# A change to a kernel

A Trainium2 kernel in raw Bass. Each change is traced through the code before it is run; then its result is given, and at the end why.

## The inputs

From the reference program:

~~~python
D_MODEL = 1024
BATCH = 1
SEQ = 1024
DEPTH = 1
N_META = 16
EPS = 1e-6
N_BRANCH = 4
POOL_WINDOWS = (2, 4, 8, 16)
POOL_GROUP = 64
POOL_W = POOL_GROUP * 4
MLA_HEADS = 8
QK_NOPE = 64
QK_ROPE = 32
V_DIM = 64
Q_RANK = 256
KV_RANK = 128
ROPE_THETA = 10000.0
MLA_W = MLA_HEADS * V_DIM
Q_BLOCK = 128
CONF_W = 256
CONF_K = 31
SC_W = 256
SC_K = 3
IN_SPLITS = (POOL_W, POOL_W,
             Q_RANK, KV_RANK, QK_ROPE, MLA_W,
             2 * CONF_W, CONF_W,
             3 * SC_W, SC_W,
             N_BRANCH * D_MODEL)
IN_W = sum(IN_SPLITS)
N_MEM = 256
D_MIX = D_MODEL
ML_HEADS = 4
ML_DH = D_MIX // 2 // ML_HEADS
ML_W = ML_HEADS * ML_DH
ML_CHUNK = 64
CONV_W = 4
FX_HEADS = 8
FX_DH = (D_MIX - ML_W) // FX_HEADS
FX_W = FX_HEADS * FX_DH
X_HEADS = 4
X_DH = D_MODEL // X_HEADS
D_FF = 4 * D_MODEL
IN_SIZES = (2 * ML_W, ML_W, ML_W, ML_HEADS, ML_HEADS, FX_W, FX_W, FX_W, FX_HEADS)
IN_COLS = 4 * ML_W + 2 * ML_HEADS + 3 * FX_W + FX_HEADS
def setup_inputs(seed=0):
    out = dict(first_inputs(seed))
    for name, value in second_inputs(seed + 1).items():
        if name != "x":
            out[name + "_2"] = value
    return out
def setup_inputs(seed=0):
    import zlib
    import numpy as np
    out = dict(_drawn_inputs(seed))
    spreads = {}
    factors = {'gate_bias': 8.0,
     'q_norm_g': 8.0,
     'kv_norm_g': 8.0,
     'conf_dw_b': 4.3,
     'conf_ln_g': 2.965,
     'conf_ln_b': 7.571,
     'ml_conv_b_2': 8.0,
     'ml_b_i_2': 64.0,
     'ml_b_f_2': 42.072,
     'fx_b_f_2': 34.928,
     'ln_x_2': 6.886,
     'ln_mem_2': 4.911}
    for name, (base, spread) in spreads.items():
        noise = np.random.default_rng([zlib.crc32(name.encode()), seed]).standard_normal(out[name].shape)
        drawn = base * np.exp(spread * noise) if base else spread * noise
        out[name] = __import__('jax').numpy.asarray(drawn.astype(out[name].dtype))
    for name, factor in factors.items():
        out[name] = (out[name] * factor).astype(out[name].dtype)
    return out
~~~

## The kernel

This version passes the check below. Parts that the changes do not touch are left out, as marked.

~~~python
from contextlib import ExitStack, contextmanager
import numpy as np
import concourse.bass as bass
from concourse import mybir
F32 = mybir.dt.float32
F32R = mybir.dt.float32r
ALU = mybir.AluOpType
ACT = mybir.ActivationFunctionType
AX = mybir.AxisListType
ds = bass.ds
P = 128
D = 1024
KT = D // P
S = 1024
ST = S // P
META = 16
L = META + S
A_PITCH = S + 64
HB = 512
# ... lines 20 to 94 left out
def ml_width(s):
    tb, sb = ML_STEPS[s]
    first = max(sb * P, tb * HB)
    return first, (tb + 1) * HB - first
# ... lines 99 to 188 left out
        n0 = self.n
# ... lines 190 to 193 left out
def block_kernel(nc, x_d, meta_d, units_d, blocks_d, vecs_d, grows_d, consts_d, rope_d, poolw_d, mem_d, out_d):
# ... lines 195 to 207 left out
    with ctx:
# ... lines 209 to 214 left out
        A_hi = sb("A_hi", [P, KT, A_PITCH], F32R)[:, :, A_PITCH - L:A_PITCH]
        A_lo = sb("A_lo", [P, KT, A_PITCH], F32R)[:, :, A_PITCH - L:A_PITCH]
        w_base = nc.sbuf_base
        w_raw = sb("w_raw", [P, 2, 1024])
        w_hi = sb("w_hi", [P, 2, 1024], F32R)
        w_lo = sb("w_lo", [P, 2, 1024], F32R)
# ... lines 221 to 253 left out
        cq_hi = ar("cq_hi", 32768, [P, 2, S], F32R)
        cq_lo = ar("cq_lo", 40960, [P, 2, S], F32R)
        ckv_hi = ar("ckv_hi", 49152, [P, L], F32R)
        ckv_lo = ar("ckv_lo", 53312, [P, L], F32R)
        rope = ar("rope", 57472, [P, L])
        mx_k = ar("mx_k", 61696, [P, 2, S + 64])[:, :, 64 - META:S + 64]
        mx_p = ar("mx_p", 70400, [P, 2912])
        mx_vs = ar("mx_vs", 82176, [P, 2, 10, P], F32R)
        mx_o = ar("mx_o", 92416, [P, S])
# ... lines 263 to 270 left out
        cq_raw = ar("cq_raw", 61632, [P, 2, S])
        ckv_raw = ar("ckv_raw", 70848, [P, L])
        cq_sq = ar("cq_sq", 0, [P, 2, S])
        ckv_sq = ar("ckv_sq", 8192, [P, L])
        diag = ar("diag", 12352, [P, ST, P])
        diag_meta = ar("diag_meta", 16448, [P, META])
        zc = ar("zc", 33024, [P, 2, 30 + L])
        c_gate = ar("c_gate", 41600, [P, 2, L])
# ... lines 279 to 286 left out
        sc_c = ar("sc_c", 0, [P, 2, L])
        sc_u = ar("sc_u", 8320, [P, 2, L])
# ... lines 289 to 292 left out
        pv = ar("pv", 0, [P, 2, L])
        win_a = ar("win_a", 8320, [P, L])
        win_b = ar("win_b", 12480, [P, L])
# ... lines 296 to 348 left out
        A_raw = nc.alloc_sbuf_tensor_at("A_lo_raw", [P, KT, A_PITCH], F32, offset=a_lo_base)[:, :, A_PITCH - L:A_PITCH]
        A_high = nc.alloc_sbuf_tensor_at("A_hi_raw", [P, KT, A_PITCH], F32, offset=a_base)[:, :, A_PITCH - L:A_PITCH]
# ... lines 351 to 379 left out
        ps = ctx.enter_context(nc.psum_tensor("ps", [P, 8, HB], F32))
        def pair(k):
            return ps[:, 2 * k:2 * k + 2, :]
        def quad(k):
            return ps[:, 4 * k:4 * k + 4, 0:L // 4]
# ... lines 385 to 387 left out
        w_hi_ready, w_lo_ready, unit_done = sem("w_hi_ready"), sem("w_lo_ready"), sem("unit_done")
        settled = sem("settled")
        act_chain, dve_chain = sem("act_chain"), sem("dve_chain")
        consts_in, meta_in, late_in, x_in = sem("consts_in"), sem("meta_in"), sem("late_in"), [sem(f"x_in{c}") for c in range(4)]
# ... lines 392 to 397 left out
        st_sq, st_col, st_std, st_diag, st_bc, cq_f, cq_h, cq_l = (sem(f"cq_{k}") for k in
            ("sq", "col", "std", "diag", "bc", "f", "h", "l"))
        kr_ready = sem("kr_ready")
        mx = {k: sem(f"mx_{k}") for k in ("fd", "zeros", "q", "k", "meta", "v", "sc", "nm", "p", "t", "ph", "pl", "vh", "vl", "ml", "pv", "o",
# ... lines 402 to 419 left out
        ml = {k: sem(f"ml_{k}") for k in ("negm", "fd", "z", "conv", "qh", "ql", "sc", "mask", "decay", "pT", "num", "h1", "sq",
                                          "ss", "std", "h2", "hT", "out")}
        xa = {k: sem(f"xa_{k}") for k in ("k", "fd", "hi", "lo", "sc", "nm", "p", "pn", "t", "th", "tl", "o", "out")}
# ... lines 423 to 439 left out
        def _(sp):
# ... lines 441 to 443 left out
            def fx_loads():
# ... lines 445 to 466 left out
                def next_load(n):
                    sp.wait_ge(w_lo_ready, n - 1)
# ... lines 469 to 501 left out
            def mx_loads():
                n0 = FIRST["mla_heads"]
                def next_load(n):
                    sp.wait_ge(w_lo_ready, n - 1)
# ... lines 506 to 520 left out
            def gb_first_loads(n0, units, pool_in):
# ... lines 522 to 532 left out
                for u in range(units):
                    sp.wait_ge(w_lo_ready, n0 + u - 1)
# ... lines 535 to 589 left out
            for name, iterations, widths in SEGMENTS:
# ... lines 591 to 595 left out
                elif name == "conf_in":
                    for n in range(n0 + 4, n0 + 6):
                        sp.wait_ge(w_lo_ready, n - 1)
# ... lines 599 to 601 left out
                elif name == "w_o":
                    gb_loads()
                    for u in range(8):
                        sp.wait_ge(w_lo_ready, n0 + u - 1)
# ... lines 606 to 608 left out
                elif name == "w_out":
                    for n in range(n0 + 2, n0 + 8):
                        sp.wait_ge(w_lo_ready, n - 1)
# ... lines 612 to 616 left out
                elif iterations == 1:
                    for u, width in enumerate(widths):
                        if n0 + u >= 2:
                            sp.wait_ge(w_lo_ready, n0 + u - 1)
                        load(n0 + u, (n0 + u) % 2, width)
                else:
                    with sp.Fori(0, iterations) as i:
                        for u, width in enumerate(widths):
                            sp.wait_ge(w_lo_ready, i * len(widths) + (n0 + u - 1))
# ... lines 626 to 638 left out
            sp.wait_ge(w_lo_ready, UNITS)
# ... lines 640 to 690 left out
        def _(pool):
            def low(n, slot):
                pool.wait_ge(w_hi_ready, n + 1)
                nc.gpsimd.tensor_tensor(w_lo[:, slot, :], w_raw[:, slot, :], w_hi[:, slot, :].bitcast(F32),
                                        ALU.subtract).then_inc(w_lo_ready, 1)
# ... lines 696 to 704 left out
            def low_held(n, e_hi, e_lo, count):
                for u in range(count):
                    pool.wait_ge(w_hi_ready, n + u + 1)
                    nc.gpsimd.tensor_tensor(e_lo[:, u, :], w_raw[:, (n + u) % 2, :], e_hi[:, u, :].bitcast(F32),
                                            ALU.subtract).then_inc(w_lo_ready, 1)
# ... lines 710 to 751 left out
            first = FIRST["sc_in"]
            lows(n0 + 10, first + 2)
# ... lines 754 to 756 left out
            low(first + 2, first % 2)
            token_sum(2)
            token_sum(3)
            low(first + 3, (first + 1) % 2)
            token_sum(4)
            token_low(0)
            low(first + 4, first % 2)
            token_sum(5)
            token_low(1)
            low(first + 5, (first + 1) % 2)
            token_sum(6)
            token_sum(7)
            low(first + 6, first % 2)
            token_sum(8)
            token_sum(9)
            low(first + 7, (first + 1) % 2)
            token_low(2)
            low(first + 8, first % 2)
            token_low(3)
            lows(first + 9, first + 12)
            lows(first + 12, a)
# ... lines 778 to 789 left out
            def normalised(h, lows_done):
# ... lines 791 to 793 left out
                pool.wait_ge(w_lo_ready, lows_done)
# ... lines 795 to 868 left out
        def _(pe):
            def passes(outs, slot, off, kts, m, hi, lo, step=P, first=True, final=True):
                last = None
                for j, k in enumerate(kts):
                    o = off + j * step
                    for q, (w, v) in enumerate(((w_hi, hi), (w_hi, lo), (w_lo, hi))):
                        for out, cols in outs:
                            last = nc.tensor.matmul(out, w[:, slot, o:o + m], v[:, k, cols] if k is not None else v[:, cols],
                                                    start=(first and j == 0 and q == 0),
                                                    stop=(final and j == len(kts) - 1 and q == 2))
                return last
            def halves(k, rows=slice(0, P), off=META):
                return [(ps[rows, 2 * k, :], slice(off, off + HB)), (ps[rows, 2 * k + 1, :], slice(off + HB, off + S))]
            def unit(n, slot, k):
                pe.wait_ge(w_lo_ready, n + 1)
                passes(halves(k), slot, 0, range(KT), P, A_hi, A_lo).then_inc(unit_done, 1)
            def unit_meta(n, slot, k):
                pe.wait_ge(w_lo_ready, n + 1)
                q = L // 4
                passes([(ps[:, 4 * k + c, 0:q], slice(c * q, (c + 1) * q)) for c in range(4)], slot, 0, range(KT), P,
# ... lines 889 to 908 left out
            def lead_in(c0, n0, units, pairs=(0, 1), half=1):
                cols = slice(META + half * HB, META + (half + 1) * HB)
                def work(o):
# ... lines 912 to 914 left out
                    for u in range(units):
                        if o == 4:
                            pe.wait_ge(w_lo_ready, n0 + u + 1)
                        for k in range(2 * (o - 4), 2 * (o - 4) + 2):
                            for q, (w, v) in enumerate(((w_hi, A_hi), (w_hi, A_lo), (w_lo, A_hi))):
# ... lines 920 to 922 left out
            def lead_out(name, n0, units, pairs=(0, 1), half=0):
                pe.wait_ge(s_norm["lo"], NORM_END[name])
                for u in range(units):
                    passes(halves(pairs[u])[half:half + 1], (n0 + u) % 2, 0, range(KT), P, A_hi, A_lo).then_inc(unit_done, 1)
            def sweep_unit(n, slot, kp, hi, lo, off, tiles=TILES, free=None, signal=True, bank=0, low=None):
                pe.wait_ge(w_lo_ready, n + 1)
                last = None
                for o, t in enumerate(tiles):
# ... lines 931 to 936 left out
                    for j, q in parts:
                        k, (v, w) = 2 * kp + j, ((hi, w_hi), (hi, w_lo), (lo, w_hi))[q]
# ... lines 939 to 945 left out
            def sweep_tiles(n, e_hi, e_lo, hi, lo, off, free, then=None, two=False):
                held = [(e_hi, e_lo, kp) for kp in range(4)]
                if two:
                    held[2:] = [(w_hi, w_lo, n % 2), (w_hi, w_lo, (n + 1) % 2)]
                for o, t in enumerate(TILES):
                    free(o)
                    tok = slice(off + t * P, off + (t + 1) * P)
                    for kp, (wh, wl, slot) in enumerate(held):
                        if o == 0:
                            pe.wait_ge(w_lo_ready, n + kp + 1)
# ... lines 956 to 961 left out
                            last.then_inc(unit_done, 1)
                    if o + 1 < ST:
                        last.then_inc(bank_done, 1)
                    if then is not None:
                        then(o)
            pe.wait_ge(consts_in, 32)
            pe.wait_ge(s_norm["xn"], 1)
            for j in range(KT):
                last = nc.tensor.transpose(ps[:, 4, j * META:(j + 1) * META], pre_t[1][0:META, 0, j * P:(j + 1) * P],
                                           ident[0:META, 0:META])
            last.then_inc(s_norm["tr"], 1)
            n0 = FIRST["mla_in"]
            lead = lead_in(1, n0, 2, (2, 3), half=0)
            for t in range(ST):
                pe.wait_ge(s_norm["xn"], t + 2)
                if t >= 2:
                    pe.wait_ge(s_norm["lo"], t)
                transposes(lambda j: pre_t[1][:, (t + 1) % 2, j * P:(j + 1) * P],
                           lambda j: ps[:, 2 * (t % 2) + j // 4, (j % 4) * P:(j % 4 + 1) * P], KT).then_inc(s_norm["tr"], 1)
                lead(t)
            lead_out("pre", n0, 2, (2, 3), half=1)
            unit_meta(n0 + 2, n0 % 2, 0)
            pe.wait_ge(st_sq, 1)
            for b in range(ST):
                for t in range(2):
                    last = nc.tensor.matmul(ps[:, 5, 32 + b:33 + b], cq_sq[:, t, b * P:(b + 1) * P], ones[:, 0:1],
                                            start=(t == 0), stop=(t == 1))
            last.then_inc(st_col, 1)
            pe.wait_ge(w_lo_ready, n0 + 4)
            outs = halves(3)
            slot = (n0 + 3) % 2
            passes(outs, slot, 0, range(0, 4), P, A_hi, A_lo, final=False)
            pe.wait_ge(in_evac, 3)
            pe.wait_ge(st_diag, 1)
# ... lines 996 to 1008 stand in the diff
                pe.wait_ge(w_lo_ready, n + 1)
                last = passes([(ps[:, bank, :], slice(hb * HB, hb * HB + HB))], n % 2, 256 * e, range(2), P, cq_hi, cq_lo)
                last.then_inc(*((unit_done, 1) if e and hb else (mx["fd"], 1)))
            pe.wait_ge(st_diag, 2)
            for hb in range(2):
                nc.tensor.matmul(ps[:, hb, :], ones, diag[:, 4 * hb:4 * hb + 4, :], start=True, stop=True)
            nc.tensor.matmul(ps[:, 5, 64:64 + META], ones[0:META, :], diag_meta[0:META, :], start=True, stop=True).then_inc(st_bc, 1)
            def mx_key(h, bank):
                n, e = n0 + 2 * (h // 2), h % 2
                pe.wait_ge(w_lo_ready, n + 1)
                for hb in (1, 0):
                    o, cols = 512 + 128 * e + 64 * (1 - hb), slice(META + hb * HB, META + hb * HB + HB)
                    for x, (w, v) in enumerate(((w_hi, ckv_hi), (w_hi, ckv_lo), (w_lo, ckv_hi))):
                        last = nc.tensor.matmul(ps[:, bank, :], w[:, n % 2, o:o + P], v[:, cols], start=(hb == 1 and x == 0),
                                                stop=(hb == 0 and x == 2))
                last.then_inc(mx["fd"], 1)
            def mx_value(i, hb, bank):
                n = n0 + 2 * i
                pe.wait_ge(w_lo_ready, n + 1)
                for b in range(4):
                    cols = slice(META + (4 * hb + b) * P, META + (4 * hb + b + 1) * P)
                    for x, (v, w) in enumerate(((ckv_hi, w_hi), (ckv_hi, w_lo), (ckv_lo, w_hi))):
                        last = nc.tensor.matmul(ps[:, bank, b * P:(b + 1) * P], v[:, cols], w[:, n % 2, 832:960],
                                                start=(x == 0), stop=(x == 2))
                last.then_inc(mx["fd"], 1)
            def mx_gate(i, hb, part):
                n = n0 + 2 * i + 1
                if part == 0:
                    pe.wait_ge(w_lo_ready, n + 1)
                cols = slice(META + hb * HB, META + hb * HB + HB)
                for x in range(12 * part, 12 * part + 12):
                    k = x // 3
                    w, v = ((w_hi, A_hi), (w_hi, A_lo), (w_lo, A_hi))[x % 3]
                    last = nc.tensor.matmul(ps[:, 7, :], w[:, n % 2, k * P:(k + 1) * P], v[:, k, cols], start=(x == 0), stop=(x == 23))
                if part:
                    last.then_inc(*((unit_done, 1) if hb else (mx["fd"], 1)))
            def mx_fill(h, s):
                i, none = h // 2, lambda: None
                def key():
                    mx_key(h + 1, 1)
                def query(hb, bank, ready=None):
                    def work():
                        if ready is not None:
                            pe.wait_ge(*ready)
                        mx_query(h + 1, hb, bank)
# ... lines 1054 to 1076 left out
            def mx_scores(h, s):
# ... lines 1078 to 1086 left out
                for ab in range(2):
# ... lines 1088 to 1099 left out
                    for at_, c, w in parts:
                        x, y = max(at_, d), min(at_ + w, d + P)
                        last = nc.tensor.matmul(flat[:, at_:at_ + w], mx_q[:, e, qs], mx_k[:, e, c:c + w], start=True, stop=x >= y)
                        if x < y:
                            last = nc.tensor.matmul(flat[:, x:y], mx_ident[:, :], mx_future[:, x - d:y - d], start=False, stop=True)
                    if ab == 0 and j == 3:
                        last = nc.tensor.matmul(ps[:, 1, 400:400 + META], mx_q[:, e, (qb + 1) * P:(qb + 2) * P], mx_k[:, e, 0:META],
# ... lines 1107 to 1118 left out
                        pe.wait_ge(mx["pl"], g - 1)
                    at_ = [base + 2 * c * P, base + n + 48 + 2 * c * P]
                    at_ += [at_[0] + P, at_[1] + P] if c < j else [at_[1] + P, base + n]
                    for x, o in enumerate(at_):
                        last = nc.tensor.transpose(ps[:, 4 + g % 2, x * P:(x + 1) * P], mx_p[:, o:o + P], ident)
                    last.then_inc(mx["t"], 1)
            def mx_row_turn(h):
                g, e = MX_CHUNKS * h + 10, h % 2
                pe.wait_ge(mx["pl"], g - 1)
                pe.wait_ge(mx["inv"], h + 1)
                nc.tensor.transpose(ps[0:ST, 4 + g % 2, 0:P], stat[:, 16 + 8 * e:24 + 8 * e], ident).then_inc(mx["t"], 1)
            def mx_values(h, s):
                k, e, j = 4 * h + s, h % 2, MX_J[s]
                pe.wait_ge(mx["pl"], MX_CHUNKS * h + MX_FIRST[s] + j + 1)
                if s == 0:
                    pe.wait_ge(mx["vl"], h + 1)
                    pe.wait_ge(mx["ml"], 2 * h + 2)
                if k == 0:
                    pe.wait_ge(mx["meta"], 2)
                if k >= 1:
                    pe.wait_ge(mx["o"], k)
                r0 = (k % 2) * 256
                whole = [(kb, t) for kb in range(2 * j + 1) for t in (mx_th, mx_tl)]
                for x, (kb, t) in enumerate(whole[:1] + [(kb, t) for kb in ("own", "meta_a", "meta_b") for t in (mx_th, mx_tl)] + whole[1:]):
                    end = MX_T_AT[j] + j
                    if kb == "own":
                        v, w, out = mx_vs[:, e, 2 * j + 1, :], t[:, end, 256:384], ps[:, 6, r0 + P:r0 + 256]
                    elif kb == "meta_a":
                        v, w, out = mx_vs[:, e, 8, :], t[:, end, 384:512], ps[:, 6, r0:r0 + P]
                    elif kb == "meta_b":
                        v, w, out = mx_vs[:, e, 9, :], t[:, end, 384:512], ps[:, 6, r0 + P:r0 + 256]
                    else:
                        cols = slice((kb % 2) * 256, (kb % 2) * 256 + 256)
                        v, w, out = mx_vs[:, e, kb, :], t[:, MX_T_AT[j] + kb // 2, cols], ps[:, 6, r0:r0 + 256]
# ... lines 1153 to 1163 stand in the diff
                for x, (v, w) in enumerate(((ckv_hi, w_hi), (ckv_hi, w_lo), (ckv_lo, w_hi))):
                    nc.tensor.matmul(ps[0:64, 1, h * META:(h + 1) * META], w[:, slot, h * 64:(h + 1) * 64], v[:, 0:META],
                                     start=(x == 0), stop=(x == 2))
            for x, (v, w) in enumerate(((ckv_hi, w_hi), (ckv_hi, w_lo), (ckv_lo, w_hi))):
                last = nc.tensor.matmul(ps[0:META, 6, :], v[:, 0:META], w[:, slot, HB:2 * HB], start=(x == 0), stop=(x == 2))
            last.then_inc(unit_done, 1)
            mx_value(0, 0, 4)
            mx_value(0, 1, 5)
            mx_scores(0, 0)
            mx_query(1, 0, 7)
            for h in range(HEADS):
                for s in range(4):
                    j = MX_J[s]
                    behind_scores, at_end = mx_fill(h, s)
                    mx_turn(h, s, range(0, min(2, j + 1)))
                    if s < 3:
                        mx_scores(h, s + 1)
                    elif h + 1 < HEADS:
                        mx_scores(h + 1, 0)
                    if j >= 2:
                        mx_turn(h, s, (2,))
                    behind_scores()
                    if s or h:
                        mx_values(*((h, s - 1) if s else (h - 1, 3)))
                    if j >= 3:
                        mx_turn(h, s, (3,))
                    if s == 3:
                        mx_row_turn(h)
                    at_end()
            mx_values(7, 3)
            pe.wait_ge(mx["sil"], 8)
            pe.wait_ge(mx["pl"], MX_CHUNKS * HEADS)
            n0 = FIRST["conf_in"]
            for u in range(6):
# ... lines 1198 to 1206 left out
            def gates(b, kts, hi, lo, after_first=None, before_product=None, banks=None):
                n0 = FIRST[f"gates_{b}"]
                def four_tiles(i):
                    for h in range(2):
# ... lines 1211 to 1217 left out
                        pe.wait_ge(w_lo_ready, i * 6 + (n0 + u + 1))
# ... lines 1219 to 1222 left out
                        for e in range(2):
                            pe.wait_ge(g_mul, i * 4 + (GATED[b] + 2 * h + e + 1))
                            last = passes(halves(2 + e, off=0), (n0 + u) % 2, e * kts * P, range(kts), P, hi, lo)
# ... lines 1226 to 1325 left out
            def pool_products():
                pe.wait_ge(late_in, 32)
# ... lines 1328 to 1368 left out
            def first_qk(ks):
                cols = slice(META + HB, META + 2 * HB)
                for k in ks:
                    for q, (w, v) in enumerate(((w_hi, A_hi), (w_hi, A_lo), (w_lo, A_hi))):
                        nc.tensor.matmul(ps[:, 3, :], w[:, (n0 + 1) % 2, k * P:(k + 1) * P], v[:, k, cols],
                                         start=(k == 0 and q == 0), stop=(k == KT - 1 and q == 2))
            for o in range(5, ST):
                ln1_tile(o)
                ln1_lead(o)
                if o == 5:
                    pe.wait_ge(y_cp, 2 * ST)
                    pe.wait_ge(w_lo_ready, n0 + 2)
# ... lines 1381 to 1407 left out
            def ml_fill(p):
                m, part = p // 2, p % 2
                n, hb = n0 + m // 2, m % 2
                if part == 0:
                    if hb == 0:
                        pe.wait_ge(w_lo_ready, n + 1)
# ... lines 1414 to 1418 left out
                for x in range(12 * part, 12 * part + 12):
                    k = x // 3
                    w, v = ((w_hi, A_hi), (w_hi, A_lo), (w_lo, A_hi))[x % 3]
                    last = nc.tensor.matmul(ps[:, 4 + m % 2, :], w[:, n % 2, k * P:(k + 1) * P], v[:, k, cols],
                                            start=(x == 0), stop=(x == 23))
                if part:
                    last.then_inc(*((unit_done, 1) if hb else (ml["fd"], 1)))
# ... lines 1426 to 1483 left out
            def fx_half(m, bank, lo, hi):
                u, hb = m // 2, m % 2
                if lo == 0:
                    pe.wait_ge(w_lo_ready, n0 + u + 1)
# ... lines 1488 to 1490 left out
                for x in range(lo, hi):
                    k, q = x // 3, x % 3
                    w, v = ((w_hi, A_hi), (w_hi, A_lo), (w_lo, A_hi))[q]
# ... lines 1494 to 1555 left out
            def fx_fill(piece):
                if piece <= FX_FILL:
                    fx_half(3 + piece // 2, 7, 12 * (piece % 2), 12 * (piece % 2) + 12)
                else:
                    q = piece - FX_FILL - 1
                    n = FIRST["x_k"] + q
                    pe.wait_ge(w_lo_ready, n + 1)
# ... lines 1563 to 1567 left out
                    for x in range(24):
                        k = x // 3
                        w, v = ((w_hi, mem_hi_a), (w_hi, mem_lo_a), (w_lo, mem_hi_a))[x % 3]
# ... lines 1571 to 1615 left out
            def xv_part(n, mt, a, bank, lo, hi):
                for x in range(lo, hi):
                    j = x // 3
                    v, w = ((mem_hi_x, w_hi), (mem_hi_x, w_lo), (mem_lo_x, w_hi))[x % 3]
# ... lines 1620 to 1623 left out
            for u in range(6):
                if u == 4:
                    pe.wait_ge(xa["lo"], 1)
                pe.wait_ge(w_lo_ready, n0 + u + 1)
# ... lines 1628 to 1632 left out
            def xq_part(m, lo, hi):
                h, f, dt = m // 4, m // 2 % 2, m % 2
                n = n0 + 2 * h + dt
                if lo == 0:
                    pe.wait_ge(w_lo_ready, n + 1)
# ... lines 1638 to 1641 left out
                for x in range(lo, hi):
                    k = x // 3
                    w, v = ((w_hi, A_hi), (w_hi, A_lo), (w_lo, A_hi))[x % 3]
                    last = nc.tensor.matmul(ps[:, 4 + m % 2, :], w[:, n % 2, k * P:(k + 1) * P], v[:, k, xa_tokens(f, META)],
                                            start=(x == 0), stop=(x == 23))
                if hi == 24:
                    last.then_inc(*((unit_done, 1) if f else (xa["fd"], 1)))
            def xfill(g, part):
# ... lines 1650 to 1653 left out
                elif t < 6:
                    a, mt = (t - 2) // 2, t % 2
                    if part == 0 and mt == 0:
                        pe.wait_ge(w_lo_ready, n0 + 8 + a + 1)
# ... lines 1658 to 1761 left out
        def _(act):
            chain = Chain(act, act_chain)
            fn = nc.scalar.activation
            def feed(n, slot, half):
                act.wait_ge(w_landed[slot], (half + 1) * 16)
                fn(w_hi[:, slot, :], w_raw[:, slot, :], ACT.Copy).then_inc(w_hi_ready, 1)
            def feed_held(n, e_hi, count=2):
                for u in range(count):
                    act.wait_ge(w_landed[(n + u) % 2], ((n + u) // 2 + 1) * 16)
                    fn(e_hi[:, u, :], w_raw[:, (n + u) % 2, :], ACT.Copy).then_inc(w_hi_ready, 1)
# ... lines 1772 to 1785 left out
            def after(n_first, i, per, u):
                n = n_first + u
                if isinstance(i, int):
                    n += i * per
                    if n + 2 < UNITS:
                        act.wait_ge(unit_done, n + 1)
                        feed(n + 2, n % 2, (n + 2) // 2)
                else:
                    act.wait_ge(unit_done, i * per + (n + 1))
                    feed(i * per + (n + 2), n % 2, i * (per // 2) + (n + 2) // 2)
# ... lines 1796 to 1831 left out
            act.dma_start(consts[:, :, :], consts_d).then_inc(consts_in, 16)
            for c in range(4):
                act.dma_start(X[:, 2 * c:2 * c + 2, :], x_t[:, 2 * c:2 * c + 2, :]).then_inc(x_in[c], 16)
            act.dma_start(pool_w[:, :, :], poolw_d).then_inc(late_in, 16)
            act.dma_start(rope[:, :], rope_d).then_inc(late_in, 16)
            feed(0, 0, 0)
            feed(1, 1, 0)
            act.wait_ge(meta_in, 16)
            act.wait_ge(consts_in, 32)
            chain(fn(pre_t[2][0:META, :], meta_x[0:META, :], ACT.Square, accum_out=stat[0:META, 16:17]))
            fn(stat[0:META, 17:18], stat[0:META, 16:17], ACT.Sqrt, scale=1.0 / D, bias=vec("eps", rows=slice(0, META)))\
                .then_inc(s_norm["std"], 1)
            for t in range(ST + 1):
                if t < ST:
                    act.wait_ge(x_in[t // 2], 16)
                    chain(fn(pre_t[2][:, :], X[:, t, :], ACT.Square, accum_out=stat[:, t:t + 1]))
                    fn(stat[:, 8 + t:9 + t], stat[:, t:t + 1], ACT.Sqrt, scale=1.0 / D, bias=vec("eps")).then_inc(s_norm["std"], 1)
                act.wait_ge(s_norm["tr"], t + 1)
                if t == 0:
                    fn(A_hi[:, :, 0:META], ps[:, 4, 0:KT * META].rearrange("p (a b) -> p a b", b=META), ACT.Copy)\
                        .then_inc(s_norm["hi"], 1)
                else:
                    fn(A_hi[:, :, META + (t - 1) * P:META + t * P], pair((t - 1) % 2).rearrange("p a (b c) -> p (a b) c", c=P),
                       ACT.Copy).then_inc(s_norm["hi"], 1)
            n0 = FIRST["mla_in"]
            act.wait_ge(s_norm["lo"], ST + 1)
            for u in range(2):
                done(n0, 0, 4, u)
                fn(cq_raw[:, u, :], pair(2 + u), ACT.Identity).then_inc(in_evac, 1)
                after(n0, 0, 4, u)
            act.wait_ge(in_evac, 2)
            fn(cq_sq[:, :, :], cq_raw[:, :, :], ACT.Square).then_inc(st_sq, 1)
            act.wait_ge(st_col, 1)
            fn(stat[:, 32:40], ps[:, 5, 32:40], ACT.Sqrt, scale=1.0 / 256, bias=vec("eps")).then_inc(st_std, 1)
            fn(quarters(ckv_raw[:, :]), quad(0), ACT.Identity).then_inc(in_evac, 1)
# ... lines 1867 to 1879 stand in the diff
            def mx_key_take(h, bank):
                e = h % 2
                act.wait_ge(mx["fd"], MX_FILLED["key", h])
                for hb in range(2):
                    fn(mx_k[0:64, e, META + hb * HB:META + (hb + 1) * HB], ps[64 * hb:64 * hb + 64, bank, :], ACT.Copy).then_inc(mx["k"], 1)
                act.wait_ge(mx["meta"], 1)
                fn(mx_k[0:64, e, 0:META], mx_km[0:64, h * META:(h + 1) * META], ACT.Copy).then_inc(mx["k"], 1)
            def mx_value_take(i, hb, bank):
                act.wait_ge(mx["fd"], MX_FILLED["value", i, hb])
                if i:
                    act.wait_ge(mx["vl"], 2 * i)
                fn(mx_vraw[:, 4 * hb:4 * hb + 4, :], ps[:, bank, :].rearrange("p (a b) -> p a b", b=P), ACT.Identity).then_inc(mx["v"], 1)
            def mx_value_high(h):
                c, e = 64 * (h % 2), h % 2
                act.wait_ge(mx["v"], 2 * (h // 2) + 2)
                act.wait_ge(mx["meta"], 2)
                act.wait_ge(mx["zeros"], 1)
                if h >= 2:
                    act.wait_ge(mx["pv"], 4 * (h - 1))
                fn(mx_vs[:, e, 0:ST, c:c + 64], mx_vraw[:, :, c:c + 64], ACT.Copy).then_inc(mx["vh"], 1)
                for ab, r0 in enumerate((0, 32)):
                    fn(mx_vs[r0:r0 + META, e, 8 + ab, c:c + 64], mx_vm[0:META, 64 * h:64 * h + 64], ACT.Copy).then_inc(mx["vh"], 1)
            def mx_silu(i, hb):
                if hb:
                    act.wait_ge(unit_done, n0 + 2 * i + 2)
                else:
                    act.wait_ge(mx["fd"], MX_FILLED["gate", i])
                    if i:
                        act.wait_ge(mx["out"], i)
                fn(mx_sil[:, hb * HB:(hb + 1) * HB], ps[:, 7, :], ACT.Silu).then_inc(mx["sil"], 1)
            def mx_high(i):
                act.wait_ge(mx["g"], i + 1)
                if i == 2:
                    act.wait_ge(mx["vl"], HEADS)
                fn(mla_hi[:, i, :], mx_sil[:, :], ACT.Copy).then_inc(mx["hi"], 1)
            def mx_early(h, s):
# ... lines 1916 to 1921 left out
                if s == 1 and odd:
                    mx_silu(i, 0 if i == 3 else 1)
                    if i < 3:
                        after(n0, 0, 8, 2 * i + 1)
                if s == 2 and not odd and i:
                    mx_high(i - 1)
                if s == 3 and not odd:
                    if i < 3:
                        mx_silu(i, 0)
                    after(n0, 0, 8, 2 * i)
                if s == 3 and odd:
                    if i < 3:
                        mx_value_take(i + 1, 0, 7)
                    else:
                        mx_silu(3, 1)
                        after(n0, 0, 8, 7)
# ... lines 1938 to 1978 left out
            after(m0, 0, 1, 0)
# ... lines 1980 to 1982 left out
            for h in range(HEADS):
                for s in range(4):
# ... lines 1985 to 2000 left out
                    if k == 0:
                        act.wait_ge(kr_ready, 2)
                        for band in (slice(64, 96), slice(96, 128)):
                            fn(mx_k[band, 1, :], mx_k[band, 0, :], ACT.Copy).then_inc(mx["k"], 1)
            mx_high(3)
            n0 = FIRST["conf_in"]
            for u in range(6):
# ... lines 2008 to 2014 left out
                after(n0, 0, 6, u)
# ... lines 2016 to 2018 left out
            def gates(b, branch, after_first=None, before_last=None):
                n0 = FIRST[f"gates_{b}"]
                sigs = (sig, sig_mla)
                def four_tiles(i):
                    for h in range(2):
                        for e in range(2):
# ... lines 2025 to 2030 left out
                            after(n0, i, 6, u)
# ... lines 2032 to 2035 left out
                        after(n0, i, 6, 3 * h + 2)
# ... lines 2037 to 2051 left out
            for u in range(8):
# ... lines 2053 to 2057 left out
                after(n0, 0, 8, u)
# ... lines 2059 to 2098 left out
            for t in range(2):
# ... lines 2100 to 2102 left out
                after(n0, 0, 4, t)
# ... lines 2104 to 2135 left out
            def split_hi(src, ready, tiles=range(KT)):
                for k in tiles:
                    ready(k)
                    fn(A_hi[:, k, META:L], src[:, k, :], ACT.Copy).then_inc(sp_hi, 1)
# ... lines 2140 to 2165 left out
            act.dma_start(post_g[:, :], grows_d[1:2, :].to_broadcast([P, D])).then_inc(late_in, 16)
# ... lines 2167 to 2175 left out
            for kp in range(2):
                after(n0, 0, 8, kp)
# ... lines 2178 to 2200 left out
            after(n0, 0, 1, 0)
# ... lines 2202 to 2210 left out
            for u in range(2):
                done(n0, 0, 2, u)
                fn(qz[:, u, 3:3 + S], pair(1 + u), ACT.Identity).then_inc(ml["z"], 1)
                after(n0, 0, 2, u)
# ... lines 2215 to 2232 left out
            after(n0, 0, 4, 0)
            ml_silu(0, 1)
            for kp in range(1, 3):
                after(n0, 0, 4, kp)
# ... lines 2237 to 2244 left out
            after(n0, 0, 4, 3)
            act.wait_ge(r_new, 3)
            n0 = FIRST["ml_heads"]
            def ml_take(m):
# ... lines 2249 to 2252 left out
                else:
                    act.wait_ge(ml["fd"], m // 2 + 1)
# ... lines 2255 to 2260 left out
                if hb:
                    after(n0, 0, 10, m // 2)
# ... lines 2263 to 2309 left out
            def fx_values():
                for kp in range(3):
                    after(n0, 0, 4, kp)
# ... lines 2313 to 2315 left out
                after(n0, 0, 4, 3)
# ... lines 2317 to 2416 left out
            for u in range(2):
                after(n0, 0, 8, u)
# ... lines 2419 to 2430 left out
            for u in range(6):
                after(n0, 0, 6, u)
# ... lines 2433 to 2438 left out
            def xq_high(m):
# ... lines 2440 to 2442 left out
                else:
                    act.wait_ge(xa["fd"], 2 * h + dt + 1)
# ... lines 2445 to 2447 left out
                if f:
                    after(n0, 0, 10, 2 * h + dt)
# ... lines 2450 to 2478 left out
            for g in range(32):
# ... lines 2480 to 2482 left out
                if (h, t) == (3, 6):
                    act.wait_ge(unit_done, n0 + 10)
                    fn(x_vh[:, 0, :, :], ps[:, 4:6, 0:256], ACT.Copy).then_inc(xa["hi"], 1)
                    after(n0, 0, 10, 9)
# ... lines 2487 to 2489 left out
                if (h, t) == (3, 4):
                    after(n0, 0, 10, 8)
# ... lines 2492 to 2500 left out
            for u in range(2):
                after(n0, 0, 8, u)
# ... lines 2503 to 2629 left out
        def _(dve):
# ... lines 2631 to 2665 left out
                    dve.wait_ge(s_norm["std"], 1)
                    chain(v.reciprocal(stat[0:META, 17:18], stat[0:META, 17:18]))
                    v.scalar_tensor_tensor(xn[0:META, 0, :], meta_x[0:META, :], stat[0:META, 17:18], g[0:META, :],
                                           ALU.mult, ALU.mult).then_inc(s_norm["xn"], 1)
                nt = t + 1
                if nt < ST:
                    dve.wait_ge(s_norm["std"], nt + 2)
                    chain(v.reciprocal(stat[:, 8 + nt:9 + nt], stat[:, 8 + nt:9 + nt]))
                    if nt >= 1:
                        dve.wait_ge(s_norm["tr"], nt)
                    v.scalar_tensor_tensor(xn[:, (nt + 1) % 2, :], X[:, nt, :], stat[:, 8 + nt:9 + nt], g[:, :],
                                           ALU.mult, ALU.mult).then_inc(s_norm["xn"], 1)
                dve.wait_ge(s_norm["hi"], t + 2)
                if t < 0:
                    v.tensor_tensor(A_lo[:, :, 0:META], ps[:, 4, 0:KT * META].rearrange("p (a b) -> p a b", b=META),
                                    A_hi[:, :, 0:META].bitcast(F32), ALU.subtract).then_inc(s_norm["lo"], 1)
                else:
                    cols = slice(META + t * P, META + (t + 1) * P)
                    v.tensor_tensor(A_lo[:, :, cols], pair(t % 2).rearrange("p a (b c) -> p (a b) c", c=P),
                                    A_hi[:, :, cols].bitcast(F32), ALU.subtract).then_inc(s_norm["lo"], 1)
            n0 = FIRST["mla_in"]
            r64, r96 = slice(64, 96), slice(96, 128)
            def rotary(dst_of, src_of, tmp, rope_cols):
                chain(v.tensor_tensor(tmp[r64, 0:rope_cols.stop - rope_cols.start], src_of(r96), rope[r96, rope_cols], ALU.mult))
                chain(v.tensor_tensor(dst_of, src_of(r64), rope[r64, rope_cols], ALU.mult))
                return v.tensor_tensor(dst_of, dst_of, tmp[r64, 0:rope_cols.stop - rope_cols.start], ALU.add)
            id_b = ident.rearrange("p (a c) -> p a c", a=1).to_broadcast([P, ST, P])
            def diagonal(dst, c):
                return v.tensor_tensor(dst, id_b, stat[:, c:c + 8].rearrange("p (a b) -> p a b", b=1).to_broadcast([P, ST, P]),
                                       ALU.mult)
            dve.wait_ge(st_std, 1)
            chain(v.reciprocal(stat[:, 32:40], stat[:, 32:40]))
            diagonal(diag[:, :, :], 32).then_inc(st_diag, 1)
            dve.wait_ge(st_bc, 1)
# ... lines 2700 to 2723 stand in the diff
                i, e = h // 2, h % 2
                cols = slice(hb * HB, hb * HB + HB)
                if e and hb:
                    dve.wait_ge(unit_done, n0 + 2 * i + 1)
                else:
                    dve.wait_ge(mx["fd"], MX_FILLED["query", h, hb])
                v.scalar_tensor_tensor(mx_q[:, e, cols], ps[:, bank, :], 96 ** -0.5, rope[:, META + cols.start:META + cols.stop],
                                       ALU.mult, ALU.mult).then_inc(mx["q"], 1)
            def mx_meta_low(h):
                c, e = 64 * (h % 2), h % 2
                for x, r0 in enumerate((0, 32)):
                    dve.wait_ge(mx["vh"], 3 * h + x + 2)
                    v.tensor_tensor(mx_vs[r0:r0 + META, e, 8 + x, 64 - c:128 - c], mx_vm[0:META, 64 * h:64 * h + 64],
                                    mx_vs[0:META, e, 8, c:c + 64].bitcast(F32), ALU.subtract).then_inc(mx["ml"], 1)
            def mx_scores_of(j, ab):
                n = (2 * j + ab + 1) * P + (0 if (j, ab) == (3, 1) else META)
                return ps[:, 2 * ab:2 * ab + 2, :].rearrange("p a b -> p (a b)")[:, 0:n] if n > HB else ps[:, 2 * ab, 0:n]
            def mx_maximum(h, s, ab):
                k, e, j = 4 * h + s, h % 2, MX_J[s]
                c = 64 + 8 * e + 2 * j + ab
                dve.wait_ge(mx["sc"], 2 * k + ab + 1)
                if (j, ab) == (3, 0):
                    chain(v.tensor_reduce(stat[:, 32 + e:33 + e], ps[:, 1, 400:400 + META], AX.X, ALU.max, negate=True))
                if (j, ab) == (3, 1):
                    chain(v.tensor_reduce(stat[:, 34 + e:35 + e], mx_scores_of(j, ab), AX.X, ALU.max, negate=True))
                    v.tensor_tensor(stat[:, c:c + 1], stat[:, 32 + e:33 + e], stat[:, 34 + e:35 + e], ALU.min).then_inc(mx["nm"], 1)
                else:
                    v.tensor_reduce(stat[:, c:c + 1], mx_scores_of(j, ab), AX.X, ALU.max, negate=True).then_inc(mx["nm"], 1)
            def mx_turned_low(h, s, cs):
                j = MX_J[s]
                for c in cs:
                    g, o = MX_CHUNKS * h + MX_FIRST[s] + c, MX_T_AT[j] + c
                    dve.wait_ge(mx["ph"], 10 * h + MX_FIRST[s] + c + 1)
                    v.tensor_tensor(mx_tl[:, o, :], ps[:, 4 + g % 2, :], mx_th[:, o, :].bitcast(F32), ALU.subtract).then_inc(mx["pl"], 1)
            def mx_take(h, s):
# ... lines 2759 to 2763 left out
                v.tensor_tensor(mx_o[own, j * 256:j * 256 + 256], ps[own, 6, r0:r0 + 256], mx_low[own, k % 2, :], ALU.add)\
# ... lines 2765 to 2772 left out
            def mx_gated(i):
                dve.wait_ge(mx["si"], i + 1)
                dve.wait_ge(mx["o"], 8 * i + 8)
                v.tensor_tensor(mx_sil[:, :], mx_sil[:, :], mx_o[:, :], ALU.mult).then_inc(mx["g"], 1)
# ... lines 2777 to 2783 left out
            dve.wait_ge(cq_l, 2)
# ... lines 2785 to 2830 left out
            for t in range(2):
                dve.wait_ge(unit_done, n0 + 3 + t)
                v.tensor_tensor(quarters(zc[:, t, 30:30 + L]), quad(t), quarters(c_gate[:, t, :]), ALU.mult).then_inc(cz, 1)
# ... lines 2834 to 2844 left out
            def gates(b, first, kind, before_last=None):
                n0 = FIRST[f"gates_{b}"]
                if first:
# ... lines 2848 to 2941 left out
            def wadd(dst, src, lag, first, rows=slice(0, P)):
                chain(v.tensor_tensor(dst[rows, first:L], src[rows, first:L], src[rows, first - lag:L - lag], ALU.add))
            def pool_mean(t):
                return v.scalar_tensor_tensor(pool_p[:, t, :], win_a[:, META:L], vec("pool_inv", t), pv[:, t, META:L],
# ... lines 2946 to 2948 left out
            chain(v.tensor_copy(win_a[q64, META:L], win_b[q64, META:L]))
# ... lines 2950 to 3005 left out
                    v.tensor_tensor(G22[:, part, :], G22[:, part, :], G12[:, part, :], ALU.add).then_inc(ff["add"], 1)
# ... lines 3007 to 3015 left out
            def split_lo_tile(key, src, k):
                dve.wait_ge(sp_hi, SPLIT[key] + k + 1)
                v.tensor_tensor(A_lo[:, k, META:L], src[:, k, :], A_hi[:, k, META:L].bitcast(F32), ALU.subtract)\
# ... lines 3019 to 3032 left out
            chain(v.tensor_copy(win_a[0:64, META:L], win_b[0:64, META:L]))
# ... lines 3034 to 3095 left out
            dve.wait_ge(late_in, 48)
# ... lines 3097 to 3519 left out
                    v.tensor_tensor(Q22[:, part, :], Q22[:, part, :], Q12[:, part, :], ALU.add).then_inc(ff["add"], 1)
# ... lines 3521 to 3546 left out
            for n in range(FF_N):
# ... lines 3548 to 3561 left out
                first, second = m % 2 == 0, m % 2 == 1
# ... lines 3563 to 3572 left out
                if first and j == 4:
# ... lines 3574 to 3583 left out
                if first and j == 6:
# ... lines 3585 to 3596 left out
                if first and j == 6:
# ... lines 3598 to 3628 left out
        for hb in range(2):
# ... lines 3630 to 3755 left out
def _rope():
    f = np.float32
    inv = (f(1.0) / (f(10000.0) ** (np.arange(0, 32, 2, dtype=f) / f(32)))).astype(f)
    ang = np.arange(L, dtype=f)[None, :] * inv[:, None]
    cos, sin = np.cos(ang).astype(f), np.sin(ang).astype(f)
    t = np.ones((P, L), f)
# ... lines 3762 to 3764 left out
def kernel(**inputs):
# ... lines 3766 to 3772 left out
    arrays = {
# ... lines 3774 to 3781 left out
        "rope": _rope(),
# ... lines 3783 to 3791 left out
~~~

## The check

Each version is built for the chip and then run in the instruction-level simulator with its race detector on. The run must end, and the outputs must be finite and agree with the reference within bounds. A version can fail by a data race, a semaphore race, a deadlock, NaN or inf, wrong values, a read of memory that it has not written, or a refusal by the build. The simulator fills memory that was never written with NaN and refuses most reads of bytes that still belong to an earlier tile. The race detector takes semaphore waits and drains, with what follows from them, as order. Queue order serves between TensorE's matmuls and transposes, except in the row-tile case below; on another engine it does not order a compute instruction's write after an earlier compute instruction's read, whatever the distance. It also counts as data races, when nothing orders them, two engines on one PSUM bank and 32-partition quadrant, reads included; two matmuls from different row tiles of one tiling mode into one bank and quadrant; and two Pool instructions in which different Q7 cores both read or both write the same 16 partitions, the cores being counted from each operand's start partition. A wait on an engine's compute instruction covers its earlier compute instructions. Most reads of SBUF or PSUM bytes last written under another tensor's name are refused, padding included.

## Change 1, to the kernel above

~~~diff
--- before.py
+++ after.py
@@ -996,13 +996,13 @@
             for hb in range(2):
                 last = nc.tensor.matmul(ps[:, 2 + hb, :], ones, diag[:, 4 * hb:4 * hb + 4, :], start=True, stop=True)
             last.then_inc(st_bc, 1)
-            passes(outs, slot, 4 * P, range(4, KT), P, A_hi, A_lo, first=False)
-            passes([(ps[:, 5, 0:META], slice(0, META))], slot, 0, range(KT), P, A_hi, A_lo).then_inc(unit_done, 1)
             pe.wait_ge(st_sq, 2)
             for b in range(ST):
                 nc.tensor.matmul(ps[:, 5, 40 + b:41 + b], ckv_sq[:, META + b * P:META + (b + 1) * P], ones[:, 0:1],
                                  start=True, stop=True)
             nc.tensor.matmul(ps[0:META, 5, 48:49], ckv_sq[:, 0:META], ones[:, 0:1], start=True, stop=True).then_inc(st_col, 1)
+            passes(outs, slot, 4 * P, range(4, KT), P, A_hi, A_lo, first=False)
+            passes([(ps[:, 5, 0:META], slice(0, META))], slot, 0, range(KT), P, A_hi, A_lo).then_inc(unit_done, 1)
             m0, n0 = FIRST["mla_meta"], FIRST["mla_heads"]
             def mx_query(h, hb, bank):
                 n, e = n0 + 2 * (h // 2), h % 2
@@ -1153,11 +1153,19 @@
                     last = nc.tensor.matmul(out, v, w, start=(x == 0), stop=(x == len(whole) + 5))
                 last.then_inc(mx["pv"], 1)
             pe.wait_ge(cq_l, 1)
-            mx_query(0, 0, 2)
-            mx_query(0, 1, 3)
+            pe.wait_ge(w_hi_ready, n0 + 1)
+            for x, (w, a) in enumerate(((w_hi, cq_hi), (w_hi, cq_lo), (w_lo, cq_hi))):
+                if x == 2:
+                    pe.wait_ge(w_lo_ready, n0 + 1)
+                for hb in range(2):
+                    for k in range(2):
+                        last = nc.tensor.matmul(ps[:, 2 + hb, :], w[:, n0 % 2, k * P:(k + 1) * P], a[:, k, hb * HB:(hb + 1) * HB],
+                                                start=(x == 0 and k == 0), stop=(x == 2 and k == 1))
+                    if x == 2:
+                        last.then_inc(mx["fd"], 1)
             pe.wait_ge(cq_l, 2)
+            mx_key(0, 0)
             pe.wait_ge(kr_ready, 1)
-            mx_key(0, 0)
             pe.wait_ge(w_lo_ready, m0 + 1)
             slot = m0 % 2
             for h in range(HEADS):
@@ -1867,13 +1875,13 @@
             after(n0, 0, 4, 2)
             act.wait_ge(in_evac, 3)
             fn(ckv_sq[:, :], ckv_raw[:, :], ACT.Square).then_inc(st_sq, 1)
-            act.wait_ge(cq_f, 1)
-            fn(cq_hi[:, :, :], cq_raw[:, :, :], ACT.Copy).then_inc(cq_h, 1)
-            after(n0, 0, 4, 3)
             act.wait_ge(st_col, 2)
             fn(stat[:, 40:48], ps[:, 5, 40:48], ACT.Sqrt, scale=1.0 / 128, bias=vec("eps")).then_inc(st_std, 1)
             fn(stat[0:META, 48:49], ps[0:META, 5, 48:49], ACT.Sqrt, scale=1.0 / 128, bias=vec("eps", rows=slice(0, META)))\
                 .then_inc(st_std, 1)
+            act.wait_ge(cq_f, 1)
+            fn(cq_hi[:, :, :], cq_raw[:, :, :], ACT.Copy).then_inc(cq_h, 1)
+            after(n0, 0, 4, 3)
             act.wait_ge(cq_f, 2)
             fn(ckv_hi[:, :], ckv_raw[:, :], ACT.Copy).then_inc(cq_h, 1)
             m0, n0 = FIRST["mla_meta"], FIRST["mla_heads"]
@@ -2700,24 +2708,26 @@
             bc = pair(1).rearrange("p a b -> p (a b)")
             chain(v.scalar_tensor_tensor(cq_raw[:, 0, :], cq_raw[:, 0, :], vec("q_g", 0), bc, ALU.mult, ALU.mult))
             v.scalar_tensor_tensor(cq_raw[:, 1, :], cq_raw[:, 1, :], vec("q_g", 1), bc, ALU.mult, ALU.mult).then_inc(cq_f, 1)
-            dve.wait_ge(cq_h, 1)
-            v.tensor_tensor(cq_lo[:, :, :], cq_raw[:, :, :], cq_hi[:, :, :].bitcast(F32), ALU.subtract).then_inc(cq_l, 1)
-            dve.wait_ge(unit_done, n0 + 4)
-            dve.wait_ge(late_in, 32)
-            chain(rotary(mx_k[r64, 0, META:L], lambda r: ps[r, 6:8, :], mx_o, slice(META, L)))
             dve.wait_ge(st_std, 3)
             chain(v.reciprocal(stat[:, 40:48], stat[:, 40:48]))
             chain(v.reciprocal(stat[0:META, 48:49], stat[0:META, 48:49]))
             chain(v.tensor_scalar(diag_meta[0:META, :], ident[0:META, 0:META], stat[0:META, 48:49], None, ALU.mult))
             diagonal(diag[:, :, :], 40).then_inc(st_diag, 1)
+            dve.wait_ge(cq_h, 1)
+            v.tensor_tensor(cq_lo[:, :, :], cq_raw[:, :, :], cq_hi[:, :, :].bitcast(F32), ALU.subtract).then_inc(cq_l, 1)
+            dve.wait_ge(unit_done, n0 + 4)
+            dve.wait_ge(late_in, 32)
+            chain(v.tensor_tensor(mx_o[r64, :], ps[r96, 6:8, :], rope[r96, META:L], ALU.mult))
+            chain(v.tensor_tensor(mx_k[r64, 0, META:L], ps[r64, 6:8, :], rope[r64, META:L], ALU.mult))
             dve.wait_ge(st_bc, 2)
             chain(v.scalar_tensor_tensor(ckv_raw[:, 0:META], ckv_raw[:, 0:META], vec("kv_g"), ps[:, 5, 64:64 + META], ALU.mult, ALU.mult))
             v.scalar_tensor_tensor(ckv_raw[:, META:L], ckv_raw[:, META:L], vec("kv_g"), pair(0).rearrange("p a b -> p (a b)"),
                                    ALU.mult, ALU.mult).then_inc(cq_f, 1)
+            chain(v.tensor_tensor(mx_k[r64, 0, META:L], mx_k[r64, 0, META:L], mx_o[r64, :], ALU.add))
+            dve.wait_ge(cq_h, 2)
+            v.tensor_tensor(ckv_lo[:, :], ckv_raw[:, :], ckv_hi[:, :].bitcast(F32), ALU.subtract).then_inc(cq_l, 1)
             chain(rotary(mx_k[r64, 0, 0:META], lambda r: ps[r, 5, 0:META], mx_o, slice(0, META)))
             dve.sem_inc(kr_ready, 1)
-            dve.wait_ge(cq_h, 2)
-            v.tensor_tensor(ckv_lo[:, :], ckv_raw[:, :], ckv_hi[:, :].bitcast(F32), ALU.subtract).then_inc(cq_l, 1)
             v.tensor_copy(mx_k[r96, 0, :], mx_k[r64, 0, :]).then_inc(kr_ready, 1)
             n0 = FIRST["mla_heads"]
             def mx_query_take(h, hb, bank):
~~~

### Trace

1. The hunks, in the diff's order.
- PE, 996: the `ckv_sq` column sums (bank 5, cols 40:49, `st_col` to 2) move ahead of the second half of unit n0+3 (banks 6 and 7) and of its META part (bank 5, cols 0:16, `unit_done`).
- PE, 1153: `mx_query(0,0,2)` and `mx_query(0,1,3)` become an inline loop over banks 2 and 3 that waits on `w_hi_ready` first and on `w_lo_ready` later. `mx_key(0, 0)` moves ahead of the `kr_ready` wait.
- ACT, 1867: the two Sqrt reads of bank 5 move ahead of the `cq_hi` copy and `after(n0, 0, 4, 3)`.
- DVE, 2700: the `st_std` 3 reciprocals and `st_diag` 2 move ahead of `cq_lo` and the rotary. The rotary is split, with its add after `cq_f` 2. `ckv_lo` moves ahead of the META rotary.

2. PE around bank 5, in issue order. `st_sq` 1, then the `cq_sq` sums into cols 32:40, then `st_col` 1. Next come `w_lo_ready` n0+4, half of the unit into banks 6 and 7, waits `in_evac` 3 and `st_diag` 1, the broadcast into banks 2 and 3, and `st_bc` 1. Then `pe.wait_ge(st_sq, 2)`, eight matmuls to `ps[:, 5, 40 + b:41 + b]`, and one to `ps[0:META, 5, 48:49]` with `st_col` 2. `passes(outs, ...)` and `passes([(ps[:, 5, 0:META], slice(0, META))], ...)` follow. The body of `passes` is fully printed and holds no wait.

3. Is the first bank 5 read by ACT, `ps[:, 5, 32:40]`, clear of the new column sums? It increments `st_std` to 1, DVE waits for `st_std` 1 before the diagonal that gives `st_diag` 1, and PE waits for `st_diag` 1 before the moved sums. That pair is ordered.

4. Is the second read clear of the META part? ACT runs `act.wait_ge(st_col, 2)` and then `fn(stat[:, 40:48], ps[:, 5, 40:48], ACT.Sqrt, ...)`, and another on `ps[0:META, 5, 48:49]`. After the `st_col` increment PE issues 4 k-tiles × 3 products × 2 halves = 24 matmuls into banks 6 and 7, and then 24 small ones into `ps[:, 5, 0:META]` with m = P, so all four quadrants of bank 5 are written. For order, PE would have to wait on something ACT signals after the Sqrt, such as `st_std` 2 or 3, directly or through DVE. The last PE wait before these writes is `st_sq` 2, which ACT raises before it even waits for `st_col` 2. The next is `st_diag` 2, which is after them.

5. Could the reverse order hold, with ACT reading only after PE has finished? ACT waits for `st_col` 2 only, an increment on a matmul issued before the META part. `unit_done` n0+4 is consumed later, by `after(n0, 0, 4, 3)`, which the change also moved behind the Sqrt. So neither side is ordered with the other. The columns differ (0:16 against 40:49), yet the Trainium skill's page on PSUM says TensorE writing and ScalarE reading one bank and quadrant collide even at disjoint columns. The check counts exactly this.

6. How did the earlier order close it? The META part came before the sums, so `st_col` 2 covered it by matmul completion order. The next bank 5 write, cols 64:80, was behind `st_diag` 2, which follows `st_std` 3. The move removes that cover. The 24 large matmuls between are only time, not order.

7. Accumulation bits in bank 5: the `start` of the META part clears bits over the bank, but each `ckv_sq` column sum is a single closed matmul whose data stay. The `kv` values are not harmed, and no accumulation group is open across the `start`.

8. Is there a cycle? ACT needs `st_col` 2, for which PE needs `in_evac` 3, `st_diag` 1 and `st_sq` 2, all raised earlier. DVE needs `st_std` 3, raised directly after `st_col` 2, then `cq_h` 1, for which ACT needs only `cq_f` 1, raised before the DVE wait. `unit_done` n0+4 needs no later DVE step. PE waits for `st_diag` 2, now raised earlier, then `cq_l` 1, raised before DVE waits for `st_bc` 2. `cq_l` 2 needs `cq_h` 2, which follows `cq_f` 2, before the key product. No cycle shows.

9. Moved `diag` write on DVE: the first reader of `diag` is the broadcast of `st_bc` 1, already waited for. The second diagonal may therefore overwrite it. Banks 0 and 1 for the second broadcast were read by ACT before `in_evac` 3, which PE has waited for.

10. The inline query loop. Passes x = 0 and 1 read `w_hi`, covered by `w_hi_ready` n0+1; pass x = 2 reads `w_lo` after `w_lo_ready` n0+1. Banks 2 and 3 each get one `start` (x = 0, k = 0) and one `stop` (x = 2, k = 1), and different banks do not clear each other's bits. `mx["fd"]` rises by 2, as with two `mx_query` calls at e = 0. DVE's reads of `pair(1)` precede `cq_f` 1, which leads to `cq_l` 1.

11. `mx_key(0, 0)` before `kr_ready` 1: it writes bank 0, which DVE last reads in the `ckv_raw` product, before `cq_f` 2 and so before `cq_l` 2. DVE's remaining read, the META rotary, is of bank 5. The writes of banks 1 and 6 stay behind `kr_ready` 1, so this move is sound.

12. Split rotary: `mx_o[r64, :]` takes inputs that both start at partition 96, one in PSUM and one in SBUF. The add reads `mx_k` and `mx_o`, both chained writes with r64 starts. The META rotary rewrites `mx_o` only after the chained add. The exact body of `Chain` is left out, though its use is unchanged.

13. Weighing: only step 4 leaves a fault, and it depends on no schedule, since nothing connects the META matmuls in bank 5 with ACT's Sqrt reads. Deadlock, unwritten reads and refusals find no support in the printed lines. The forecast is a data race on PSUM bank 5 between PE and ACT.

Verdict before the run: it fails with a data race (chance of passing: 4 in 100).

### Result

The version failed with a data race.

~~~text
PsumBankConflict: PSUM bank conflict (core 0): PE WRITE(ps) and the earlier Activation READ(ps) both use PSUM bank 5, partitions 0-31, and nothing orders them: the earlier instruction is Activation instruction #50 and engine PE is only synchronized with Activation instructions through #48.
Prior Instruction I-15976 : ACT Activation out=[dt.float32@stat_set+48:[[96, 16], [1, 1]]] in=[dt.float32@ps_set+2608:[[4096, 16], [1, 1]], dt.float32@vecs_set+159:[[160, 16], [1, 1]], 0.0078125, 0] func=ActivationFunctionType.Sqrt  update:S[cq_std]++1
Current Instruction I-1997 :  PE Matmult out=[dt.float32@ps_set+2560:[[4096, 128], [1, 16]]] in=[dt.float32r@A_hi_set+48:[[8704, 128], [1, 16]], dt.float32r@w_hi_set+1024:[[2048, 128], [1, 128]]] start_tensor_calc=True stop_tensor_calc=False tile_size=(128, 128) tile_position=(0, 0) 
~~~

## Trying a fix

Steps 4 and 5 found this race. PE writes `ps` from 2560, bank 5 columns 0:16; Activation #50 is the META Sqrt reading 2608, column 48. PE reaches only #48. The repair must order PE behind `st_std` 3, keeping both moves.

~~~diff
--- before.py
+++ after.py
@@ -1003,4 +1003,5 @@
             nc.tensor.matmul(ps[0:META, 5, 48:49], ckv_sq[:, 0:META], ones[:, 0:1], start=True, stop=True).then_inc(st_col, 1)
             passes(outs, slot, 4 * P, range(4, KT), P, A_hi, A_lo, first=False)
+            pe.wait_ge(st_std, 3)
             passes([(ps[:, 5, 0:META], slice(0, META))], slot, 0, range(KT), P, A_hi, A_lo).then_inc(unit_done, 1)
             m0, n0 = FIRST["mla_meta"], FIRST["mla_heads"]
~~~

The third `st_std` increment sits on the META Sqrt, and its wait also covers the Sqrt of columns 40:48, so both reads precede the META matmuls. ACT reaches that increment after `st_col` 2, already issued by PE, and neither Sqrt needs `unit_done` n0+4, so no cycle arises. The remaining risk is a second fault hidden by the first, in the inline query loop, the early `mx_key(0, 0)` or the split rotary; their printed orders look closed. Chance of passing: 90 in 100.

The patched version passed the check.

The run confirms that `pe.wait_ge(st_std, 3)` closes the race and that no second fault shows in the simulator; the patched version was not run on a chip. The patch cures the fault and keeps every move of the change. It gives up the overlap of the META part with ACT's two Sqrt reads, while the matmuls into banks 6 and 7 may still overlap them. The other hunks passed together; none was tested alone.

## Why change 1 failed

The deciding rule is in the check's text and in the Trainium skill's page on PSUM: TensorE writing and ScalarE reading one bank and quadrant at once collide, even at disjoint columns. By that page an overlap on a chip raises an error and mostly corrupts the read (not run).

Before the change the META part came ahead of the sums, so `st_col` 2 covered it, and the next bank 5 write stood behind `st_diag` 2.

The trace in hindsight. Step 4 decided it, and steps 5 and 6 hold too: they give the collision rule and the lost cover. Step 4 was wrong in one point: it offered `st_std` 2 as enough, but that increment sits on the Sqrt of columns 40:48 and leaves the META Sqrt of column 48, the one in the message, unordered; only `st_std` 3 covers both. The counts hold: 4 × 3 × 2 = 24 matmuls into banks 6 and 7, then 8 × 3 = 24 into bank 5. The pass of the patched version agrees with steps 8 to 12: no deadlock, and the check accepts the other moves together. Step 12 relied on `Chain`, whose body is left out.

To carry over. When matmuls are moved past the increment that releases another engine's read, check every later write to the same PSUM bank and quadrant, other columns included, for waits that order it behind that read, directly or through another engine.
